# A change to a kernel

A Trainium2 kernel in raw Bass. Each change is traced through the code before it is run; then its result is given, and at the end why.

## The inputs

From the reference program:

~~~python
D_MODEL = 1024
BATCH = 1
SEQ = 256
DEPTH = 2
N_MIXERS = 4
GROUP_WIDTH = D_MODEL // N_MIXERS
HEADS = 4
HEAD_DIM = GROUP_WIDTH // HEADS
CONV_WIDTH = 3
SGU_CHUNK = 128
GLA_KEY_DIM = HEAD_DIM // 2
GLA_GATE_RANK = 16
GLA_GATE_NORMALIZER = 16.0
LA_CHUNK = 16
D_FF = 2816
N_EXPERTS = 8
TOP_K = 2
D_FF_EXPERT = 3584
N_MOD = 6
N_DENSE_LAYERS = (DEPTH + 1) // 2
N_MOE_LAYERS = DEPTH // 2
EPS = 1e-6
PROJ_SIZES = (
    GROUP_WIDTH, GROUP_WIDTH, GROUP_WIDTH,
    GROUP_WIDTH, GROUP_WIDTH,
    HEADS * GLA_KEY_DIM, HEADS * GLA_KEY_DIM, GROUP_WIDTH,
    GLA_GATE_RANK, GROUP_WIDTH,
    GROUP_WIDTH, GROUP_WIDTH, GROUP_WIDTH, GROUP_WIDTH,
)
IN_PROJ_WIDTH = sum(PROJ_SIZES)
N_EVEN = (DEPTH + 1) // 2
N_ODD = DEPTH // 2
RMS_EPS = 1e-6
GDN_HEADS = 4
GDN_DK = 128
GDN_DV = 128
GDN_QK_W = GDN_HEADS * GDN_DK
GDN_V_W = GDN_HEADS * GDN_DV
GDN_CONV = 4
GDN_CHUNK = 64
POOL_WINDOWS = (2, 4, 8, 16)
POOL_GROUPS = len(POOL_WINDOWS)
POOL_GROUP_W = 128
ATT_DH = 128
def setup_inputs(seed=0):
    out = dict(first_inputs(seed))
    for name, value in second_inputs(seed + 1).items():
        if name != "x":
            out[name + "_2"] = value
    return out
def setup_inputs(seed=0):
    import zlib
    import numpy as np
    out = dict(_drawn_inputs(seed))
    spreads = {}
    factors = {'norm_mix_g': 2.978,
     'norm_ffn_g': 3.814,
     'final_norm_g': 2.713,
     'sgu_norm_g': 8.0,
     'sgu_b': 8.0,
     'gla_b_gate': 6.918,
     'gla_norm_g': 8.0,
     'hgrn_lower_bounds': 5.284,
     'hgrn_norm_g': 8.0,
     'ada_b_2': 3.76,
     'norm_mix_2': 8.0,
     'norm_ffn_2': 6.972,
     'gdn_norm_2': 8.0,
     'pool_scale_2': 2.834,
     'att_q_norm_2': 8.0,
     'att_k_norm_2': 21.583,
     'ffn_conv_b_2': 26.535}
    for name, (base, spread) in spreads.items():
        noise = np.random.default_rng([zlib.crc32(name.encode()), seed]).standard_normal(out[name].shape)
        drawn = base * np.exp(spread * noise) if base else spread * noise
        out[name] = jnp.asarray(drawn.astype(out[name].dtype))
    for name, factor in factors.items():
        out[name] = (out[name] * factor).astype(out[name].dtype)
    return out
~~~

## The kernel

This version passes the check below. Parts that the changes do not touch are left out, as marked.

~~~python
from contextlib import ExitStack
import concourse.bass as bass
import numpy as np
from concourse import mybir
F32 = mybir.dt.float32
ALU = mybir.AluOpType
ACT = mybir.ActivationFunctionType
AX = mybir.AxisListType.X
P = 128
D = 1024
KD = D // P
T = 256
# ... lines 13 to 15 left out
COLS = 256
# ... lines 17 to 19 left out
MOD_LEAD = 2 * KD * P // COLS
MOD_GROUP = 3
# ... lines 22 to 43 left out
class Steps:
    def __init__(self, sem, names):
        self.sem, self.names, self.count = sem, names.split(), 0
    def step(self, name):
        assert self.names[self.count % len(self.names)] == name, (name, self.names[self.count % len(self.names)])
        self.count += 1
        return self.sem, 1
    def at(self, name, use):
        return self.sem, use * len(self.names) + self.names.index(name) + 1
# ... lines 53 to 58 left out
def stream_plan(plan):
# ... lines 60 to 64 left out
    for n, kind in enumerate(plan):
# ... lines 66 to 71 left out
        if n == 0:
            put("mod_rest", MOD_SLOTS - MOD_LEAD)
# ... lines 74 to 76 left out
    for n in range(len(plan)):
        put(f"mod{n}", MOD_SLOTS if n else MOD_LEAD)
# ... lines 79 to 117 left out
def build_program(nc, x_in, params_in, consts_in, stream_in, out, plan=PLAN):
# ... lines 119 to 123 left out
    with ExitStack() as ctx:
        def sb(name, shape):
            return ctx.enter_context(nc.sbuf_tensor(name, shape, F32))
        def sem(name):
            return ctx.enter_context(nc.semaphore(name))
        def steps(name, names):
            return Steps(sem(name), names)
# ... lines 131 to 207 left out
        column, partition = take(P), take(1)
        most = take(1)
        moe_n = taken[0]
        comb_b = take(EXPERTS * NT * P).rearrange("p (e t m) -> p e t m", e=EXPERTS, t=NT)
        spot_b = take(EXPERTS * NT * P).rearrange("p (e t m) -> p e t m", e=EXPERTS, t=NT)
        h_tok = yT[:, :, :].rearrange("p k t -> p (k t)").rearrange("p (t d) -> p t d", t=NT)
        gathered_h = pflat[:, 0:KD * P].rearrange("p (k m) -> p k m", k=KD)
        expert_out = pflat[:, 1024:2048]
        pick = pflat[:, 2048:2048 + NT * P].rearrange("p (t m) -> p t m", t=NT)
        put_back = pflat[:, 2304:2304 + T]
        taken[0] = 0
        qkv = take(12 * T).rearrange("p (n t) -> p n t", n=12)
        l2 = take(8 * T)
        ab = take(NT * 8).rearrange("p (t e) -> p t e", t=NT)
        abt = take(NT * 8).rearrange("p (t e) -> p t e", t=NT)
        beta, gdec, anex, gccol, egc, kdf, bege = take(8), take(8), take(4), take(8), take(8), take(8), take(8)
        spread = take(2 * 8 * P).rearrange("p (a n m) -> p a n m", a=2, n=8)
        dec = take(8 * P)
        decs = take(8 * P)
        egrow = take(4 * P)
        qg = take(4 * P)
        kb = take(8 * P).rearrange("p (t n) -> p t n", t=NT)
        LT = take(8 * P).rearrange("p (t n) -> p t n", t=NT)
        PT = take(8 * P).rearrange("p (t n) -> p t n", t=NT)
        vb = take(8 * P)
        kbe, kdec = take(4 * P), take(4 * P)
        poolb = [ff_hid[:, :, :], pflat[:, 5120:6144].rearrange("p (n t) -> p n t", n=4)]
        X = pflat[:, 0:1024].rearrange("p (t n) -> p t n", t=NT)
        XT = pflat[:, 1024:2048].rearrange("p (t n) -> p t n", t=NT)
        Y = pflat[:, 2048:3072].rearrange("p (t n) -> p t n", t=NT)
        poolx = pflat[:, 4096:5120].rearrange("p (n t) -> p n t", n=4)
        MT = ff_silu[:, :, :].rearrange("p a t -> p (a t)").rearrange("p (t n) -> p t n", t=NT)
        vnew = l2[:, 0:1024].rearrange("p (t n) -> p t n", t=NT)
        wTn, S1 = l2[:, 1024:1536], l2[:, 1536:2048]
        zsilu = ff_mid[:, :, :].rearrange("p a t -> p (a t)")
        gosq = spread[:, 0, :, :].rearrange("p n m -> p (n m)")
        gorn = spread[:, 1, :, :].rearrange("p n m -> p (n m)")
        used.append(taken[0])
        taken[0] = 0
        qraw = take(2 * 512).rearrange("p (a n) -> p a n", a=2)
        qsq = take(2 * 512).rearrange("p (a n) -> p a n", a=2)
        qrn = take(2 * 512).rearrange("p (a n) -> p a n", a=2)
        qk = pflat[:, 0:6144].rearrange("p (b a g h t) -> p b a g h t", b=2, a=2, g=3, h=2)
        vtok = take(2 * 3 * 512).rearrange("p (b g t d) -> p b g t d", b=2, g=3, t=2)
        logit = take(2 * 768).rearrange("p (a n) -> p a n", a=2)
        prob = take(2 * 768).rearrange("p (a n) -> p a n", a=2)
        probT = take(2 * 768).rearrange("p (a n m) -> p a n m", a=2, n=6)
        top_q, neg_q, sum_q, inv_q = take(16), take(16), take(16), take(16)
        qgain = take(1)
        mod_at = work_n - MOD_SLOTS * COLS - MOD_GROUP * SLOT
        mod_ring = work[:, mod_at:mod_at + MOD_GROUP * SLOT].rearrange("p (s k n) -> p s k n", s=MOD_GROUP, k=KD)
        mod_acc = work[:, work_n - MOD_SLOTS * COLS:work_n].rearrange("p (s n) -> p s n", s=MOD_SLOTS)
        lead_ring = work[:, 0:MOD_LEAD * SLOT].rearrange("p (s k n) -> p s k n", s=MOD_LEAD, k=KD)
        lead_acc = pflat[:, 0:MOD_LEAD * COLS].rearrange("p (s n) -> p s n", s=MOD_LEAD)
        assert mod_at >= moe_n, (mod_at, moe_n)
        weights_here = [sem(f"weights_here{i}") for i in range(RING)]
        weights_used = sem("weights_used")
# ... lines 265 to 270 stand in the diff
        x_vec = steps("x_vec", "x")
        norm_act = steps("norm_act", "squares root")
        norm_pe = steps("norm_pe", "sum")
        norm_vec = steps("norm_vec", "gain rstd " + " ".join(f"s{k}" for k in range(KD)))
        shift_act = steps("shift_act", " ".join(f"h{k}" for k in range(KD)))
        proj_act = steps("proj_act", "p")
        ffn_half = sem("ffn_half")
        ffn_mid = sem("ffn_mid")
        ffn_silu = sem("ffn_silu")
        ffn_hid = sem("ffn_hid")
        ffn_conv = sem("ffn_conv")
        zero_pool = steps("zero_pool", "zero")
        lb_vec = steps("lb_vec", "max d sum inv lb om")
        lb_act = steps("lb_act", "exp")
        glow_pe = steps("glow_pe", "glow z")
        gla_act = steps("gla_act", "glow t1 ln exps gate")
        gla_vec = steps("gla_vec", "z abs min run dist ku")
        hgrn_act = steps("hgrn_act", "e lnf exps gate")
        hgrn_vec = steps("hgrn_vec", "add sig f key run dist ku")
        v_pool = steps("v_pool", "vg0 vg1 vh0 vh1")
        la_pe = steps("la_pe", " ".join(f"{n}{m}" for m in "gh" for n in ("tr", "sa", "sb", "u0", "u1", "o", "ms")))
        la_act = steps("la_act", " ".join(f"{n}{m}" for m in "gh" for n in ("ku", "osq", "root")))
        la_vec = steps("la_vec", " ".join(f"{n}{m}" for m in "gh" for n in (
            ["sa", "sb"] + [f"st{c}" for c in range(1, NCH)] + ["rn", "on", "y"])))
        sgu_pool = steps("sgu_pool", "w")
        sgu_act = steps("sgu_act", "sq root")
        sgu_vec = steps("sgu_vec", "sum mu d rs vn mix y")
        sgu_pe = steps("sgu_pe", "mix")
        conv_vec = steps("conv_vec", "cv c0 c1 c2 y")
        moe_pe = steps("moe_pe", "logits turned spots rows")
        moe_act = steps("moe_act", "turned exp rows")
        moe_vec = steps("moe_vec", "copy max neg " + " ".join(f"gt{t} eq{t} low{t} sum{t} rk{t}" for t in range(NT)) +
                        " sel pick den inv w spots spot most flag spread")
        again_here = [sem(f"again_here{i}") for i in range(RING)]
        passes = []
        for r, (here, used) in enumerate(((weights_here, weights_used), (again_here, sem("again_used")))):
            passes.append(dict(
                here=here, used=used,
                lower=steps(f"moe_lower{r}", "s"),
                picks=sem(f"moe_picks{r}"),
                backs=sem(f"moe_backs{r}"),
                gathered=sem(f"moe_gathered{r}"),
                tokens=sem(f"moe_tokens{r}"),
                silu=sem(f"moe_silu{r}"),
                hid=sem(f"moe_hid{r}"),
                turned=sem(f"moe_turned{r}"),
                hid_t=sem(f"moe_hid_t{r}"),
                outs=sem(f"moe_outs{r}"),
                scattered=sem(f"moe_scattered{r}"),
                added=sem(f"moe_added{r}")))
        gdn_pe = steps("gdn_pe", "ab gc grows l2 brows kk0 kk1 tr " +
                       " ".join(f"{s}{l}{t}" for l in range(LEVELS) for s in "yz" for t in range(NT)) +
                       " v0 w s1 v1 o ms pool")
        gdn_act = steps("gdn_act", "e ln dec silu_qk sq silu_v l2root vb " +
                        " ".join(f"y{l}{t}" for l in range(LEVELS) for t in range(NT)) +
                        " vn0 w S1 vn1 osq root zs pool")
        gdn_vec = steps("gdn_vec", "ab adt aabs b1 b2 sp g spread gcc dd dm a0 a1 a2 a3 b0 b4 b5 b6 l2i qkn kb0 kb1 qg "
# ... lines 328 to 351 left out
        def chunks_of(kind):
            return 0 if kind == "first1" else DENSE_CHUNKS
        tiles_before, total = [], 0
        for kind in plan:
            tiles_before.append(total)
            total += 2 * chunks_of(kind)
        mid_before, total = [], 0
        for kind in plan:
            mid_before.append(total)
            total += 2 * chunks_of(kind) if kind in ("even", "odd") else 0
        conv_before = [2 * DENSE_CHUNKS * sum(k in ("even", "odd") for k in plan[:n]) for n in range(len(plan))]
        proj_before = [sum({"first0": 12, "first1": 12, "even": 10, "odd": 0}[k] for k in plan[:n])
                       for n in range(len(plan))]
        def mod_columns(layer, what):
            a = layer * MODS + what * KD
            return mod[:, a:a + KD]
        def slots_before(m):
            return MOD_LEAD + (m - 1) * MOD_SLOTS if m else 0
        def cond_of(m):
            return cond[:, 0 if plan[m].startswith("first") else 1, :]
        norms = []
        for n, kind in enumerate(plan):
            norms += [(n, 0), (n, 1)] + ([(n, 2)] if kind == "first1" else [])
        def x_ready(u):
            if norms[u - 1][1] == 2:
                return norm_vec.at("s7", u - 1)
            return x_vec.at("x", u - 1 - sum(which == 2 for _, which in norms[:u]))
        def norm_gain(n, which):
            kind, layer = plan[n], LAYER[plan[n]]
            if which == 2:
                return param("final_norm_g")
            if kind.startswith("first"):
                return param(("norm_mix_g", "norm_ffn_g")[which], layer, 2)
            return param(("norm_mix_2", "norm_ffn_2")[which], {"even": 0, "odd": 1}[kind], 2)
        moe_first = place[f"ffn{plan.index('first1')}"] if "first1" in plan else 0
        EXPERT_SLOTS = 3 * EXPERT_CHUNKS
        EXPERT_ROUNDS = EXPERT_SLOTS // RING
        def each_expert(eng, visit):
            visit(0)
            with eng.Fori(1, EXPERTS - 1) as e:
                visit(e)
            visit(EXPERTS - 1)
        def expert_chunks(eng, step):
            step(0, 0, 0)
            step(0, 1, 1)
            with eng.Fori(1, EXPERT_CHUNKS // 2 - 1) as i:
                step(i, 0, None)
                step(i, 1, None)
            step(EXPERT_CHUNKS // 2 - 1, 0, EXPERT_CHUNKS - 2)
            step(EXPERT_CHUNKS // 2 - 1, 1, EXPERT_CHUNKS - 1)
        def is_first(e, c=0):
            return isinstance(e, int) and e == 0 and c in (0, 1)
        def is_last(e, c=EXPERT_CHUNKS - 1):
            return isinstance(e, int) and e == EXPERTS - 1 and c == EXPERT_CHUNKS - 1
        def more_tokens(eng):
            eng.wait_ge(*moe_vec.at("flag", 0))
            return eng.value_load(flag[0:1, 0:1], min_val=0, max_val=1) > 0
# ... lines 409 to 414 stand in the diff
                hi = max(lo, end // RING * RING)
                for n in list(range(first, lo)):
                    if n >= RING:
                        sp.wait_ge(weights_used, n - RING + 1)
                    sp.dma_start(ring[:, n % RING, :], stream_in[n]).then_inc(weights_here[n % RING], 16)
                if hi > lo:
                    with sp.Fori(lo // RING, hi // RING) as i:
                        for r in range(RING):
                            sp.wait_ge(weights_used, (i - 1) * RING + r + 1)
                            sp.dma_start(ring[:, r, :],
                                         stream_in[bass.ds(i * RING + r, 1)].rearrange("a p n -> p (a n)"))\
                              .then_inc(weights_here[r], 16)
                for n in range(hi, end):
                    sp.wait_ge(weights_used, n - RING + 1)
                    sp.dma_start(ring[:, n % RING, :], stream_in[n]).then_inc(weights_here[n % RING], 16)
            if "first1" in plan:
                moe_end = moe_first + 3 * MOE_CHUNKS
                load(0, moe_end)
                with sp.If(more_tokens(sp)):
                    sp.wait_ge(weights_used, moe_end)
                    for n in range(RING):
                        sp.dma_start(ring[:, (moe_first + n) % RING, :], stream_in[moe_first + n])\
                          .then_inc(again_here[(moe_first + n) % RING], 16)
                    with sp.Fori(1, 3 * MOE_CHUNKS // RING) as i:
                        for r in range(RING):
                            sp.wait_ge(passes[1]["used"], (i - 1) * RING + r + 1)
                            sp.dma_start(ring[:, (moe_first + r) % RING, :],
                                         stream_in[bass.ds(i * RING + (moe_first + r), 1)]
                                         .rearrange("a p n -> p (a n)"))\
                              .then_inc(again_here[(moe_first + r) % RING], 16)
                    sp.wait_ge(passes[1]["used"], 3 * MOE_CHUNKS)
                load(moe_end, total_slots)
            else:
                load(0, total_slots)
            sp.wait_ge(*x_ready(len(norms)))
            sp.dma_start(out, xT[:, :, :]).then_inc(stored, 16)
            sp.wait_ge(stored, 16)
        @block.gpsimd
        def _(pool):
            def first_mixers(l):
                n = firsts[l]
                if l == 0:
                    pool.wait_ge(consts_here, 16)
                    pool.wait_ge(params_here, 16)
                if n:
                    pool.wait_ge(*mod_rest.at("m", n))
                else:
                    pool.wait_ge(mod_part, MOD_LEAD * KD)
                for buf in (gq, gqe, hq, hqe):
                    last = pool.memset(buf, 0.0)
                last.then_inc(*zero_pool.step("zero"))
                pool.tensor_tensor(sgu_w, param("sgu_w", LAYER[plan[firsts[l]]], 2).rearrange("p (h t) -> p h t", h=HEADS),
                                   const("upto").unsqueeze(1).to_broadcast([P, HEADS, P]), ALU.mult)\
                    .then_inc(*sgu_pool.step("w"))
                for m, slot in (("g", AV), ("h", HI)):
                    if m == "g":
                        pool.wait_ge(*proj_act.at("p", proj_before[n] + 11))
                    for tt in range(NT):
                        if m == "g" and tt == 0:
                            pass
                        elif tt == 1:
                            pool.wait_ge(*la_pe.at("u0" + m, l))
                        else:
                            pool.wait_ge(*la_pe.at("u1g", l))
                        pool.tensor_tensor(
                            v_chunks.rearrange("p (c v) -> p c v", c=8),
                            proj[:, slot, tt, :].unsqueeze(1).to_broadcast([P, 8, T]),
                            const("chunk_of").unsqueeze(2).to_broadcast([P, 8, T]), ALU.mult)\
                            .then_inc(*v_pool.step(f"v{m}{tt}"))
            def even_mixers(n):
                pool.wait_ge(*proj_act.at("p", proj_before[n] + 9))
                src = poolx
                for j in range(4):
                    d, lag = poolb[j % 2], 2 ** j
                    if j:
                        pool.wait_ge(*gdn_pool.at(f"w{lag}", 0))
                    pool.tensor_copy(d[:, j:4, 0:lag], src[:, j:4, 0:lag])
                    pool.tensor_tensor(d[:, j:4, lag:T], src[:, j:4, lag:T], src[:, j:4, 0:T - lag], ALU.add)\
                        .then_inc(*gdn_pool.step(f"w{2 * lag}"))
                    src = d
                pool.wait_ge(*gdn_pool.at("w16", 0))
                counts = const("per_count").rearrange("p (g t) -> p g t", g=4)
                for g in range(4):
                    d = poolb[g % 2][:, g, :]
                    last = pool.tensor_tensor(d, d, counts[:, g, :], ALU.mult)
                last.then_inc(*gdn_pool.step("count"))
                pool.wait_ge(*gdn_pool.at("count", 0))
                for g in range(4):
                    d = poolb[g % 2][:, g, :]
                    last = pool.tensor_tensor(d, d, poolx[:, g, :], ALU.subtract)
                last.then_inc(*gdn_pool.step("less"))
                pool.wait_ge(*gdn_vec.at("b6", 0))
                for buf in (X, XT):
                    last = pool.tensor_copy(buf.rearrange("p t (h n) -> p (t h) n", h=HEADS),
                                            const("ident").unsqueeze(1).to_broadcast([P, 8, P]))
                last.then_inc(*gdn_pool.step("ident"))
            for n, kind in enumerate(plan):
                if kind.startswith("first"):
                    first_mixers(firsts.index(n))
                elif kind == "even":
                    even_mixers(n)
        @block.scalar
        def _(act):
# ... lines 518 to 524 stand in the diff
            act.activation(cond[:, 0, :], param("c"), ACT.Silu)
            act.activation(cond[:, 1, :], param("c_2"), ACT.Silu).then_inc(*cond_act.step("cond"))
            act.wait_ge(*lb_vec.at("d", 0))
            act.activation(lbw[:, 1:3, :], lbw[:, 1:3, :], ACT.Exp).then_inc(*lb_act.step("exp"))
            def norm(n, which):
                u = norms.index((n, which))
                if u == 0:
                    act.wait_ge(x_here, 16)
                else:
                    act.wait_ge(*x_ready(u))
                act.activation(yT[:, :, :], xT[:, :, :], ACT.Square).then_inc(*norm_act.step("squares"))
                act.wait_ge(*norm_pe.at("sum", u))
                act.activation(rstd[:, :], bank(4, 0, T), ACT.Sqrt, bias=EPS, scale=1.0 / D)\
                   .then_inc(*norm_act.step("root"))
                if which == 2:
                    return
                shift = mod_columns(n, 3 * which)
                for k in range(KD):
                    act.wait_ge(*norm_vec.at(f"s{k}", u))
                    act.activation(hT[:, k, :], yT[:, k, :], ACT.Identity, bias=shift[:, k:k + 1])\
                       .then_inc(*shift_act.step(f"h{k}"))
            def load_modulation(m, group):
                act.wait_ge(mod_part, group * (MOD_GROUP * KD) + slots_before(m) * KD)
                for s in range(MOD_GROUP):
                    act.dma_start(mod_ring[:, s, :, :].rearrange("p k n -> p (k n)"),
                                  stream_in[bass.ds(group * MOD_GROUP + (place[f"mod{m}"] + s), 1)]
                                  .rearrange("a p n -> p (a n)")).then_inc(mod_here, 16)
            def evacuate(n, slots):
                for s in slots:
                    act.wait_ge(weights_used, place[f"in{n}"] + s + 1)
                    act.activation(proj[:, s, :, :], bank(s % 4).rearrange("p (a t) -> p a t", a=2), ACT.Copy)\
                       .then_inc(*proj_act.step("p"))
            def exps(l, steps_act, steps_vec, decay, dist, run, e, scale):
                act.wait_ge(*steps_vec.at("dist", l))
                act.activation(e[:, 0, :], dist[:, 0, :], ACT.Exp, scale=scale)
                act.activation(e[:, 1, :], dist[:, 0, :], ACT.Exp, scale=-scale)
                act.activation(e[:, 2, :], dist[:, 1, :], ACT.Exp, scale=scale)
                act.activation(e[:, 3, :], run, ACT.Exp, scale=scale)
                act.activation(decay, run.rearrange("p (c i) -> p c i", i=LA)[:, :, LA - 1], ACT.Exp, scale=scale)\
                   .then_inc(*steps_act.step("exps"))
            def first_mixers(l):
                n = firsts[l]
                act.wait_ge(*glow_pe.at("glow", l))
                act.activation(glow[0:16, :], bank(4, 0, T)[0:16, :], ACT.Copy).then_inc(*gla_act.step("glow"))
                evacuate(n, [HF])
                act.wait_ge(*gla_vec.at("abs", l))
                act.activation(gt, gt, ACT.Exp, scale=-1.0).then_inc(*gla_act.step("t1"))
                act.wait_ge(*proj_act.at("p", proj_before[n] + HF))
                act.activation(hz, proj[:, HF, :, :].rearrange("p a t -> p (a t)"), ACT.Exp, scale=-1.0)\
                   .then_inc(*hgrn_act.step("e"))
                act.wait_ge(*gla_act.at("t1", l))
                act.activation(gt, gt, ACT.Ln, bias=1.0).then_inc(*gla_act.step("ln"))
                exps(l, gla_act, gla_vec, gdecay, gd, gb, ge, 1.0 / 16.0)
                evacuate(n, [HQ])
                act.wait_ge(*hgrn_vec.at("key", l))
                act.activation(hz, hf, ACT.Ln).then_inc(*hgrn_act.step("lnf"))
                evacuate(n, [HI, AQK])
# ... lines 582 to 806 left out
        def _(pe):
# ... lines 808 to 827 left out
            def modulate(count):
                for _ in range(min(count, MOD_SLOTS - MOD_LEAD - mod_done[0])):
# ... lines 830 to 852 left out
            def la(l, m, between):
# ... lines 854 to 880 left out
                for tt in range(NT):
# ... lines 882 to 884 left out
                    for b in range(4):
                        if m == "g":
                            last = mm(bank(b), ku_tok[:, tt * P:tt * P + P], v_chunks[:, b * 512:b * 512 + 512])
                        else:
                            f, half = b // 2, b % 2
                            v = v_chunks.rearrange("p (c v) -> p c v", c=8)[:, 4 * half:4 * half + 4, f * P:f * P + P]
# ... lines 891 to 896 left out
                for half in range(2):
                    for vt in range(2):
                        h = 2 * vt + half
                        for tt in range(NT):
                            a = vt * T + tt * P
                            mm(bank(5, a, a + P)[64 * half:64 * half + 64, :], proj[:, slot, tt, h * 64:h * 64 + 64],
                               scores[:, tt, h * P:h * P + P], vt == 0 and tt == 0, False)
                        for c in range(1, NCH):
                            a = vt * T + c * LA
                            rq = qe[:, h, c * LA:c * LA + LA] if m == "g" else qe[:, vt, half, c * LA:c * LA + LA]
                            last = mm(bank(5, a, a + LA)[64 * half:64 * half + 64, :], st[:, c, h * 64:h * 64 + 64],
# ... lines 908 to 912 left out
            def first_mixers(l):
# ... lines 914 to 925 left out
                for half in range(2):
                    for vt in range(2):
                        h = 2 * vt + half
                        for tt in range(NT):
                            a = vt * T + tt * P
                            last = mm(bank(6, a, a + P)[64 * half:64 * half + 64, :], vn[:, tt, h * 64:h * 64 + 64],
# ... lines 932 to 1130 left out
            def experts(r):
# ... lines 1132 to 1150 left out
                def up(half, s, e, i, u):
                    w = slot_here(s + half, e, i).rearrange("p (k n) -> p k n", k=4)
                    for k in range(4):
                        last = mm(bank(2 + u), gathered_h[:, 4 * half + k, :], w[:, k, :], half == 0 and k == 0,
                                  half == 1 and k == 3)
                    last.then_inc(m["used"], 1)
                def scatter(e, half):
                    if half == 0:
# ... lines 1159 to 1164 left out
                    for q in range(4):
                        d = 4 * half + q
# ... lines 1167 to 1238 left out
                up(0)
                for c in range(2):
                    up(c + 1)
                    down(c)
                with pe.Fori(0, (chunks - 1) // 2 - 1) as i:
                    for c in (2, 3):
                        up(c + 1, i)
                        down(c, i)
                for c in range(2 * ((chunks - 1) // 2), chunks - 1):
                    up(c + 1)
                    down(c)
                down(chunks - 1, final=True)
            pe.wait_ge(consts_here, 16)
            pe.wait_ge(params_here, 16)
            pe.wait_ge(mod_part, MOD_LEAD * KD)
            sum_modulation(5, lead_acc, 0, MOD_LEAD).then_inc(*mod_lead_pe.step("s"))
            for n, kind in enumerate(plan):
                if n:
                    pe.wait_ge(mod_part, slots_before(n + 1) * KD)
                    if plan[n - 1] == "first1":
                        pe.wait_ge(*x_ready(norms.index((n - 1, 2))))
                    sum_modulation(5, mod_acc, 0, MOD_LEAD).then_inc(*mod_lead_pe.step("s"))
                norm(n, 0)
                if n:
                    sum_modulation(7, mod_acc, MOD_LEAD, MOD_SLOTS).then_inc(*mod_rest_pe.step("s"))
                if kind.startswith("first"):
                    first_mixers(firsts.index(n))
                elif kind == "even":
                    even_mixers(n)
                else:
                    odd_mixers(n)
                out_product(n)
                norm(n, 1)
                if kind == "first1":
                    router(n)
                    experts(0)
                    with pe.If(more_tokens(pe)):
                        experts(1)
                    norm(n, 2)
                else:
                    feed_forward(n, kind)
        @block.vector
        def _(dve):
            def tt(o, a, b, op):
                return dve.tensor_tensor(o, a, b, op)
            def ts(o, a, s1, s2, op0, op1):
                return dve.tensor_scalar(o, a, s1, s2, op0, op1)
            def stt(o, a, s, b, op0, op1):
                return dve.scalar_tensor_tensor(o, a, s, b, op0, op1)
            def accumulate(m, slots, accs, ks, parts):
                for k in ks:
                    for s, (w, acc) in enumerate(zip(slots, accs)):
                        if k == 0:
                            last = ts(acc, w[:, 0, :], cond_of(m)[:, 0:1], None, ALU.mult, ALU.bypass)
                        else:
                            dve.wait_ge(mod_part, parts + ((k - 1) * len(slots) + s + 1))
                            last = stt(acc, w[:, k, :], cond_of(m)[:, k:k + 1], acc, ALU.mult, ALU.add)
# ... lines 1296 to 1302 stand in the diff
                           ks, group * (MOD_GROUP * KD) + slots_before(m) * KD)
            def modulation_lead(m):
                a = m * MODS
                dve.wait_ge(*mod_lead_pe.at("s", m))
                tt(mod[:, a:a + 2 * KD], bank(5, 0, 2 * KD), param("b_mod")[:, a:a + 2 * KD], ALU.add)\
                    .then_inc(*mod_lead.step("m"))
            def modulation_rest(m):
                a, b = m * MODS + 2 * KD, (m + 1) * MODS
                if m:
                    dve.wait_ge(*mod_rest_pe.at("s", m - 1))
                else:
                    dve.wait_ge(weights_used, place["mod_rest"] + MOD_SLOTS - MOD_LEAD)
                tt(mod[:, a:b], bank(7, 0, b - a), param("b_mod")[:, a:b], ALU.add).then_inc(*mod_rest.step("m"))
            def norm(n, which):
                u = norms.index((n, which))
                if which < 2:
                    dve.wait_ge(*(mod_rest if which else mod_lead).at("m", n))
                    if u:
                        dve.wait_ge(*norm_vec.at("s7", u - 1))
                    last = stt(gain[:, :], mod_columns(n, 3 * which + 1), 1.0, norm_gain(n, which), ALU.add, ALU.mult)
                else:
                    dve.wait_ge(*norm_vec.at("s7", u - 1))
                    last = dve.tensor_copy(gain[:, :], norm_gain(n, which))
                last.then_inc(*norm_vec.step("gain"))
                dve.wait_ge(*norm_act.at("root", u))
                dve.reciprocal(rstd[:, :], rstd[:, :]).then_inc(*norm_vec.step("rstd"))
                dve.wait_ge(*norm_vec.at("rstd", u))
                for k in range(KD):
                    o = xT if which == 2 else yT
                    stt(o[:, k, :], xT[:, k, :], gain[:, k:k + 1], rstd[:, :], ALU.mult, ALU.mult)\
                        .then_inc(*norm_vec.step(f"s{k}"))
            def lower_bounds():
                raw = param("hgrn_lower_bounds").rearrange("p (l f) -> p l f", l=2)
                tt(lbw[:, 0, :], raw[:, 0, :], raw[:, 1, :], ALU.max).then_inc(*lb_vec.step("max"))
                dve.wait_ge(*lb_vec.at("max", 0))
                tt(lbw[:, 1, :], raw[:, 0, :], lbw[:, 0, :], ALU.subtract)
                tt(lbw[:, 2, :], raw[:, 1, :], lbw[:, 0, :], ALU.subtract).then_inc(*lb_vec.step("d"))
                dve.wait_ge(*lb_act.at("exp", 0))
                tt(lbw[:, 3, :], lbw[:, 1, :], lbw[:, 2, :], ALU.add).then_inc(*lb_vec.step("sum"))
                dve.wait_ge(*lb_vec.at("sum", 0))
                dve.reciprocal(lbw[:, 4, :], lbw[:, 3, :]).then_inc(*lb_vec.step("inv"))
                dve.wait_ge(*lb_vec.at("inv", 0))
                dve.memset(lbs[:, 0, 0, :], 0.0)
                dve.memset(lbs[:, 0, 1, :], 1.0)
                tt(lbs[:, 1, 0, :], lbw[:, 2, :], lbw[:, 4, :], ALU.mult).then_inc(*lb_vec.step("lb"))
                dve.wait_ge(*lb_vec.at("lb", 0))
                ts(lbs[:, 1, 1, :], lbs[:, 1, 0, :], -1.0, 1.0, ALU.mult, ALU.add).then_inc(*lb_vec.step("om"))
                dve.wait_ge(*lb_vec.at("om", 0))
            def running(vec, l, run, log, dist, w):
                dve.tensor_tensor_scan(run, const("restart")[:, 0:w], log, 0.0, ALU.mult, ALU.add)\
                   .then_inc(*vec.step("run"))
                dve.wait_ge(*vec.at("run", l))
                c = run.rearrange("p (c i) -> p c i", i=LA)
                d = [dist[:, a, :].rearrange("p (c i) -> p c i", i=LA) for a in range(2)]
                shape = [P, w // LA, LA]
                tt(d[0], c, c[:, :, LA // 2:LA // 2 + 1].to_broadcast(shape), ALU.subtract)
                tt(d[1], c[:, :, LA - 1:LA].to_broadcast(shape), c, ALU.subtract).then_inc(*vec.step("dist"))
# ... lines 1360 to 1521 left out
            def experts(r):
# ... lines 1523 to 1536 left out
                def add(e, half):
                    dve.wait_ge(m["scattered"], 2 * e + (1 + half))
                    for q in range(4):
                        d = 4 * half + q
# ... lines 1541 to 1573 left out
            def even_mixers(n):
# ... lines 1575 to 1592 left out
                stt(th(gdec), abt[:, :, 4:8], 0.0, abt[:, :, 0:4], ALU.max, ALU.add).then_inc(*v.step("sp"))
                after("sp")
# ... lines 1595 to 1713 left out
            def out_update(n):
                g = mod_columns(n, 2)
                dve.wait_ge(*mod_rest.at("m", n))
                for s in range(4):
                    dve.wait_ge(weights_used, place[f"out{n}"] + s + 1)
                    for t in range(2):
                        d = 2 * s + t
                        last = stt(xT[:, d, :], bank(s, t * T, t * T + T), g[:, d:d + 1], xT[:, d, :],
                                   ALU.mult, ALU.add)
                last.then_inc(*x_vec.step("x"))
            def feed_forward(n, kind):
                base, first, chunks = tiles_before[n], place[f"ffn{n}"], chunks_of(kind)
                convolved = kind in ("even", "odd")
                def visit(c, odd):
                    late = not isinstance(c, int) or c >= 2
                    def up_here(j):
                        if j == 0:
                            dve.wait_ge(ffn_half, base // 2 + c + 1)
                        else:
                            dve.wait_ge(weights_used, ff_slot(first, c) + 2)
                    if convolved:
                        layer = LAYER[kind]
                        wa = param_at["ffn_conv_w_2"][0] + layer * FF_TILES * 3
                        ba = param_at["ffn_conv_b_2"][0] + layer * FF_TILES
                        def col(a, per, extra=0):
                            return params[:, bass.ds(c * (2 * per) + (a + extra), 1)]
                        for back in range(3):
                            if back:
                                dve.wait_ge(ffn_conv, conv_before[n] + 2 * c + back)
                            for j in range(2):
                                b = 2 * odd + j
                                if back == 0:
                                    up_here(j)
                                    if late:
                                        dve.wait_ge(ffn_silu, base + 2 * c + j - 3)
                                    last = ts(ff_mid[:, b, :], bank(4 + b, 0, T), col(wa, 3, 3 * j + 2),
                                              col(ba, 1, j), ALU.mult, ALU.add)
                                else:
                                    last = stt(ff_mid[:, b, back:T], bank(4 + b, 0, T - back),
                                               col(wa, 3, 3 * j + 2 - back), ff_mid[:, b, back:T], ALU.mult, ALU.add)
                                if back == 2:
                                    last.then_inc(ffn_mid, 1)
                            if back < 2:
                                last.then_inc(ffn_conv, 1)
                    for j in range(2):
                        b = 2 * odd + j
                        dve.wait_ge(ffn_silu, base + 2 * c + j + 1)
                        if late:
                            dve.wait_ge(weights_used, first + 3 * c - 1)
                        tt(ff_hid[:, b, :], bank(4 + b, T, 2 * T), ff_silu[:, b, :], ALU.mult).then_inc(ffn_hid, 1)
                    if n + 1 < len(plan) and not isinstance(c, int):
                        mod_parts(n + 1, c - 2, range(KD))
                each_chunk(dve, chunks, visit)
                g = mod_columns(n, 5)
                dve.wait_ge(weights_used, first + 3 * chunks)
                for d in range(KD):
                    last = stt(xT[:, d, :], bank(d // 2, d % 2 * T, d % 2 * T + T), g[:, d:d + 1], xT[:, d, :],
# ... lines 1771 to 1787 stand in the diff
                    first_mixers(firsts.index(n))
                    if n == 0:
                        modulation_rest(0)
                elif kind == "even":
                    even_mixers(n)
                else:
                    odd_mixers(n)
                out_update(n)
                norm(n, 1)
                if kind == "first1":
                    router(n)
                    experts(0)
                    with dve.If(more_tokens(dve)):
                        experts(1)
                    dve.wait_ge(passes[0]["added"], 2 * EXPERTS)
                    dve.tensor_copy(den, top).then_inc(*x_vec.step("x"))
                    norm(n, 2)
                else:
                    feed_forward(n, kind)
def column_slots(w, first=0, last=None):
    w = w[:, first:last]
    return w.reshape(KD, P, w.shape[1] // COLS, COLS).transpose(2, 1, 0, 3).reshape(-1, P, SLOT)
def row_slots(w):
    return w.reshape(w.shape[0] // COLS, 2, P, D).transpose(0, 2, 1, 3).reshape(-1, P, SLOT)
def columns(v):
    return np.asarray(v).reshape(-1, P).T
def lay_stream(a, plan):
    place = stream_plan(plan)
    stream = np.empty((place["all"], P, SLOT), np.float32)
    def put(at, slots):
        stream[at:at + len(slots)] = slots
    mods = {"first0": ("w_ada", 0), "first1": ("w_ada", 1), "even": ("ada_w_2", 0), "odd": ("ada_w_2", 1)}
    at_mod = [np.asarray(a[mods[k][0]][mods[k][1]]) for k in plan]
    lead = column_slots(at_mod[0])
    put(place["mod0"], lead[:MOD_LEAD])
    put(place["mod_rest"], lead[MOD_LEAD:])
    for n, kind in enumerate(plan):
        if n:
            put(place[f"mod{n}"], column_slots(at_mod[n]))
        at = place[f"in{n}"]
        layer = 1 if kind in ("first1", "odd") else 0
        if kind.startswith("first"):
            w = a["w_in"][layer]
            for s in range(12):
                put(at + s, column_slots(w, COLUMN_OF[s], COLUMN_OF[s] + COLS))
            put(place[f"out{n}"], column_slots(a["w_out"][layer]))
        elif kind == "even":
            w = a["ev_w_in_2"][0]
            put(at, column_slots(w, 0, 2048))
            put(at + 8, column_slots(w, 2056, 2568))
            put(place[f"out{n}"], column_slots(a["ev_w_out_2"][0]))
        else:
            w = a["od_w_in_2"][0]
            for hp in range(ATT_HEADS // 2):
                for s in range(9):
                    c = s * D + hp * COLS
# ... lines 1844 to 1919 left out
~~~

## The check

Each version is built for the chip and then run in the instruction-level simulator with its race detector on. The run must end, and the outputs must be finite and agree with the reference within bounds. A version can fail by a data race, a semaphore race, a deadlock, NaN or inf, wrong values, a read of memory that it has not written, or a refusal by the build. The simulator fills memory that was never written with NaN and refuses most reads of bytes that still belong to an earlier tile.

## Change 1, to the kernel above

~~~diff
--- before.py
+++ after.py
@@ -265,6 +265,7 @@
         x_here, params_here, consts_here, stored = sem("x_here"), sem("params_here"), sem("consts_here"), sem("stored")
         cond_act = steps("cond_act", "cond")
         mod_here = sem("mod_here")
+        lead_here = [sem(f"lead_here{i}") for i in range(MOD_LEAD // 2)]
         mod_part = sem("mod_part")
         mod_lead_pe, mod_rest_pe = steps("mod_lead_pe", "s"), steps("mod_rest_pe", "s")
         mod_lead, mod_rest = steps("mod_lead", "m"), steps("mod_rest", "m")
@@ -409,6 +410,7 @@
         block = ctx.enter_context(nc.Block())
         @block.sync
         def _(sp):
+            sp.wait_ge(lead_here[2], 32)
             def load(first, end):
                 lo = min(end, -(-first // RING) * RING)
                 lo = max(lo, min(RING, end))
@@ -518,7 +520,7 @@
             act.dma_start(params[:, :], params_in).then_inc(params_here, 16)
             for s in range(MOD_LEAD):
                 act.dma_start(lead_ring[:, s, :, :].rearrange("p k n -> p (k n)"), stream_in[place["mod0"] + s])\
-                   .then_inc(mod_here, 16)
+                   .then_inc(lead_here[s // 2], 16)
             act.dma_start(xT[:, :, :], x_in).then_inc(x_here, 16)
             act.dma_start(consts[:, :], consts_in).then_inc(consts_here, 16)
             act.wait_ge(params_here, 16)
@@ -1296,7 +1298,7 @@
                         last.then_inc(mod_part, 1)
             def mod_parts(m, group, ks):
                 if ks[0] == 0:
-                    dve.wait_ge(mod_here, group * (16 * MOD_GROUP) + 16 * (slots_before(m) + MOD_GROUP))
+                    dve.wait_ge(mod_here, group * (16 * MOD_GROUP) + 16 * (slots_before(m) - MOD_LEAD + MOD_GROUP))
                 accumulate(m, [mod_ring[:, s, :, :] for s in range(MOD_GROUP)],
                            [mod_acc[:, bass.ds(group * MOD_GROUP + s, 1), :].rearrange("p a n -> p (a n)")
                             for s in range(MOD_GROUP)],
@@ -1771,17 +1773,18 @@
                                ALU.mult, ALU.add)
                 last.then_inc(*x_vec.step("x"))
             dve.wait_ge(params_here, 16)
-            dve.wait_ge(consts_here, 16)
             lower_bounds()
             dve.wait_ge(*cond_act.at("cond", 0))
-            for half in range(2):
-                group = range(half * MOD_LEAD // 2, (half + 1) * MOD_LEAD // 2)
-                dve.wait_ge(mod_here, 16 * (group[-1] + 1))
+            for start in range(0, MOD_LEAD, 2):
+                group = range(start, start + 2)
+                dve.wait_ge(lead_here[start // 2], 32)
                 accumulate(0, [lead_ring[:, s, :, :] for s in group], [lead_acc[:, s, :] for s in group], range(KD),
                            group[0] * KD)
             for n, kind in enumerate(plan):
                 modulation_lead(n)
                 norm(n, 0)
+                if n == 0:
+                    dve.wait_ge(consts_here, 16)
                 if n:
                     modulation_rest(n)
                 if kind.startswith("first"):
~~~

### Trace

1. The diff, in order.
 - Hunk 1 creates `lead_here`, a list of `MOD_LEAD // 2` semaphores.
 - Hunk 2 makes the sync queue wait for `lead_here[2]` at 32 before any ring load.
 - Hunk 3 makes the lead DMAs into `lead_ring` increment `lead_here[s // 2]` in place of `mod_here`.
 - Hunk 4 lowers the `mod_here` threshold in `mod_parts` by `16 * MOD_LEAD`.
 - Hunk 5 drops the vector queue's early `consts_here` wait and splits the lead accumulation into groups of two with their own waits. It puts the `consts_here` wait back after `norm(0, 0)`.
 - No buffer, bank or shape changes.

2. Sizes. `MOD_LEAD = 2 * KD * P // COLS` = 2*8*128/256 = 8. So `lead_here` has indices 0 to 3, and `lead_here[2]` exists. The names `lead_here0` to `lead_here3` clash with no printed name. The chip has 256 semaphores per core, of which some are reserved. The printed `Steps` objects and plain semaphores are several dozen, plus two lists of `RING`. `RING` and some other declarations are left out, so the exact total cannot be formed. Four more is a small growth.

3. Lead DMAs. The scalar queue issues s = 0..7 with no wait in front.
 - s=0,1 go to `lead_here[0]`, s=2,3 to [1], s=4,5 to [2] and s=6,7 to [3].
 - Each DMA adds 16, so each semaphore ends at 32.

 Can a wait of 32 pass before both slots have landed? The Trainium skill's DMA page warns that two DMAs in flight sharing a semaphore can fill a partial count with each other's engine completions. Here 32 is everything the two can ever add, so it needs all increments of both. No later DMA touches these semaphores, and nothing clears them.

4. Vector loop. `range(0, MOD_LEAD, 2)` gives start = 0, 2, 4, 6.
 - start=0: group is 0,1, the wait is `lead_here[0]` at 32, and parts = 0.
 - start=4: group is 4,5, the wait is `lead_here[2]`, and parts = 4*8 = 32.
 - start=6: group is 6,7, the wait is `lead_here[3]`, and parts = 48.

 Every slot read is covered by the semaphore its own DMA increments.

5. Does the read-after-write wait inside `accumulate` hold with two slots? The line is `dve.wait_ge(mod_part, parts + ((k - 1) * len(slots) + s + 1))`.
 - start=0, k=1, s=0 waits for 1, which is the k=0, s=0 increment. k=1, s=1 waits for 2, the k=0, s=1 increment.
 - start=4: two earlier groups gave 2*16 = 32. k=4, s=1 waits for 32+6+2 = 40. The increments through k=3 number 32+8 = 40, the last being k=3, s=1.
 - start=6, k=7, s=1 waits for 48+12+2 = 62, the total through k=6.

 The value waited for has always been posted by an earlier vector instruction, the one that wrote the same accumulator. The k=0 write has no earlier writer of that accumulator. The final total is 64.

6. Consumers of `mod_part`. The tensor and pool queues wait for `MOD_LEAD * KD` = 64, and `load_modulation(1, 0)` waits for `slots_before(1) * KD` = 64. That count still means all eight lead slots have been read and accumulated. The order against reuse of `work` and `pflat` at those waits is as before.

7. `mod_here` after the change. The remaining printed incrementer is `load_modulation`, three DMAs a group, 48 a group. For m=1, `slots_before(1) - MOD_LEAD` = 0.
 - Group 0 waits for 48.
 - Group 1 waits for 96.
 - Group 7 waits for 7*48+48 = 384, if `MOD_SLOTS` is 24, as 6*1024/256 suggests.

 For m=2 the difference is `MOD_SLOTS` = 24, so group 0 waits for 384+48 = 432, which is the eight groups of m=1 plus this one. The thresholds equal the exact totals.

8. Could a later group's DMAs meet an earlier `mod_here` wait? `act.wait_ge(mod_part, group * (MOD_GROUP * KD) + slots_before(m) * KD)` holds group g+1 until 24 further increments, all posted by vector instructions that stand after the wait on group g. For m=1, g=1 the threshold is 24+64 = 88. No mixing is possible there. The initial loads used to feed this semaphore and no longer do, and their 128 is exactly what hunk 4 subtracts. Scalar lines 582 to 806 are left out, so the call sites are unseen, but neither the function nor its wait changes.

9. The sync wait. Can it close a cycle? The two DMAs that raise `lead_here[2]` are issued by the scalar queue behind only the `params` DMA and lead DMAs 0 to 3. No semaphore wait stands before them, and they need nothing from the sync queue. The wait therefore ends, and all ring loads merely start later. Tensor and scalar waits on weights are delayed, not broken. The vector lead accumulation needs `params_here`, `lb_act`, `cond_act` and `lead_here`, none of which depends on ring loads.

10. The removed `consts_here` wait. Which vector instructions now run before the consts arrive?
 - `lower_bounds()` reads `param("hgrn_lower_bounds")`, `lbw` and `lbs`. The params are covered by `dve.wait_ge(params_here, 16)`, which stays.
 - `accumulate` reads `lead_ring` and `cond`, with `cond` covered by `cond_act`.
 - `modulation_lead(0)` reads bank 5 after `mod_lead_pe`, and `param("b_mod")`.
 - `norm(0, 0)` reads `mod`, `norm_gain` (a param), `rstd`, `xT` and `gain`.

 No `const(...)` appears in any of these.

11. Did the old wait carry an order for `xT`? In `norm`, `stt(yT...)` reads `xT` after `dve.wait_ge(*norm_act.at("root", u))`. The scalar engine posts squares and root only behind `act.wait_ge(x_here, 16)`, so the landing of `xT` is ordered through that chain. So the order for `xT` does not rest on the removed wait. `gain` is written before `rstd`, and the wait on `norm_vec.at("rstd", u)` needs both increments.

12. The tensor queue uses consts for sums, but it has its own `pe.wait_ge(consts_here, 16)`, and pool has its own too. In the vector queue, `if n == 0: dve.wait_ge(consts_here, 16)` stands before `first_mixers`, whose `running` reads `const("restart")`. Since `norm(0, 0)` neither produces nor delays the consts DMA, the moved wait cannot hang. Later iterations follow it in program order.

13. The scalar and vector exchange at the start. Scalar does `cond` and then waits on `lb_vec` "d". Vector posts "d" right after params, then waits on `lb_act`, then on `cond_act`. The lead waits come after both. The order is acyclic, and dropping a wait only relaxes it.

14. Weighing. No fault is found in counts, ordering or operands. The riskiest new accesses are the vector reads of `lead_ring` under the new semaphores. `dve.wait_ge(lead_here[start // 2], 32)` closes them, because it demands the full count of the only two DMAs involved. Next is the shifted `mod_here` threshold, which matches the removed 128 exactly. The small residual risk is an unseen `mod_here` wait in the left-out lines, or the semaphore total. The forecast is that the version passes.

Verdict before the run: it passes the check (chance of passing: 95 in 100).

### Result

The version passed the check.

## Why change 1 passed

A near version failed with a semaphore race:

~~~text
SemaphoreRace: DVE (I-7234) waits for semaphore $112 mod_here >= 32, which can be met by Activation (I-377) (incremented it to 16), Activation (I-378) (incremented it to 32) and also by Activation (I-383) (incremented it to 112), Activation (I-384) (incremented it to 128): on hardware the wait may pass after either.
~~~

From that version to this one:

~~~diff
--- before.py
+++ after.py
@@ -266,4 +266,5 @@
         cond_act = steps("cond_act", "cond")
         mod_here = sem("mod_here")
+        lead_here = [sem(f"lead_here{i}") for i in range(MOD_LEAD // 2)]
         mod_part = sem("mod_part")
         mod_lead_pe, mod_rest_pe = steps("mod_lead_pe", "s"), steps("mod_rest_pe", "s")
@@ -410,5 +411,5 @@
         @block.sync
         def _(sp):
-            sp.wait_ge(mod_here, 16 * (MOD_LEAD // 2))
+            sp.wait_ge(lead_here[2], 32)
             def load(first, end):
                 lo = min(end, -(-first // RING) * RING)
@@ -520,5 +521,5 @@
             for s in range(MOD_LEAD):
                 act.dma_start(lead_ring[:, s, :, :].rearrange("p k n -> p (k n)"), stream_in[place["mod0"] + s])\
-                   .then_inc(mod_here, 16)
+                   .then_inc(lead_here[s // 2], 16)
             act.dma_start(xT[:, :, :], x_in).then_inc(x_here, 16)
             act.dma_start(consts[:, :], consts_in).then_inc(consts_here, 16)
@@ -1298,5 +1299,5 @@
             def mod_parts(m, group, ks):
                 if ks[0] == 0:
-                    dve.wait_ge(mod_here, group * (16 * MOD_GROUP) + 16 * (slots_before(m) + MOD_GROUP))
+                    dve.wait_ge(mod_here, group * (16 * MOD_GROUP) + 16 * (slots_before(m) - MOD_LEAD + MOD_GROUP))
                 accumulate(m, [mod_ring[:, s, :, :] for s in range(MOD_GROUP)],
                            [mod_acc[:, bass.ds(group * MOD_GROUP + s, 1), :].rearrange("p a n -> p (a n)")
@@ -1777,5 +1778,5 @@
             for start in range(0, MOD_LEAD, 2):
                 group = range(start, start + 2)
-                dve.wait_ge(mod_here, 16 * (group[-1] + 1))
+                dve.wait_ge(lead_here[start // 2], 32)
                 accumulate(0, [lead_ring[:, s, :, :] for s in group], [lead_acc[:, s, :] for s in group], range(KD),
                            group[0] * KD)
~~~

The easiest place to break was the pairwise wait on the lead slots. The scalar queue issues eight DMAs into `lead_ring` with no wait between them.

In the near version all eight raised `mod_here`, up to 128, and the vector queue waited for `16 * (group[-1] + 1)`, which is 32 for slots 0 and 1. The message says I-377 and I-378 can meet that wait, but so can I-383 and I-384. The Trainium skill's page on DMA agrees: in-flight DMAs that share a semaphore can fill each other's count, so 32 does not prove that slots 0 and 1 landed.

Here `.then_inc(lead_here[s // 2], 16)` gives each pair its own semaphore. The most it can hold is 2*16 = 32, the value that `dve.wait_ge(lead_here[start // 2], 32)` demands. The sync queue's wait for `lead_here[2]` is likewise a full total.

Since `mod_here` loses the lead DMAs' 128, `slots_before(m) - MOD_LEAD + MOD_GROUP` keeps its thresholds equal to the remaining totals.

The starting kernel also waited on a partial count, 64 of 128, and passed. The message does not say why the checker accepted it.

On a chip. No chip run of this version is shown, and a pass in the simulator leaves that open.

The trace in hindsight. The forecast was right. Step 3 decided it: 32 is all that the two DMAs of a pair can ever add. Steps 7 and 8 closed the shifted `mod_here` thresholds: 48, 96 and 384 for layer 1, then 432, recounted and correct. Step 5's values 40 and 62 also recount. Step 2's semaphore total, step 7's `MOD_SLOTS` of 24 (inferred from 6*1024/256) and step 8's unseen call sites rested on left-out lines. The pass settles, for the build and simulator, the doubts about an unseen `mod_here` wait and the semaphore total.

To carry over. When a wait on DMAs in flight that nothing orders against each other is split into smaller groups, check that each group has its own semaphore and waits for its full total, and that every threshold on the old semaphore is lowered by exactly the increments removed.
